# A change to a kernel

A Trainium2 kernel in raw Bass. Each change is traced through the code before it is run; then its result is given, and at the end why.

## The inputs

From the reference program:

~~~python
D_MODEL = 1024
BATCH = 1
SEQ = 256
DEPTH = 1
HEAD_DIM = 64
DA_HEADS = 4
DA_QK = DA_HEADS * 2 * HEAD_DIM
DA_V = DA_HEADS * 2 * HEAD_DIM
NA_HEADS = 8
NA_W = NA_HEADS * HEAD_DIM
GRID_W = 64
NA_ROWS = 8
NA_COLS = 16
Q_BLOCK = 128
D_FF = int(math.ceil(8 * D_MODEL / 3 / 256) * 256)
IN_COLS = 2 * DA_QK + DA_V + 3 * NA_W + 2 * D_MODEL
EPS = 1e-6
NEG = -1e30
MLA_HEADS = 8
MLA_NOPE_DIM = 64
MLA_ROPE_DIM = 32
MLA_QK_DIM = MLA_NOPE_DIM + MLA_ROPE_DIM
MLA_V_DIM = 64
MLA_WIDTH = MLA_HEADS * MLA_V_DIM
MLA_Q_RANK = 384
MLA_KV_RANK = 256
ROPE_THETA = 10000.0
GLA_HEADS = 4
GLA_DV = D_MODEL // 2
GLA_DK = GLA_DV // 2
GLA_HEAD_K = GLA_DK // GLA_HEADS
GLA_HEAD_V = GLA_DV // GLA_HEADS
GLA_GATE_RANK = 16
GLA_GATE_TAU = 16.0
GLA_CHUNK = 64
D_FF_2 = -(-8 * D_MODEL // (3 * 256)) * 256
NORM_EPS = 1e-6
IN_SIZES = (MLA_Q_RANK, MLA_KV_RANK, MLA_ROPE_DIM,
            GLA_DK, GLA_DK, GLA_DV, GLA_GATE_RANK, GLA_DV,
            D_MODEL, D_MODEL)
def setup_inputs(seed=0):
    out = dict(first_inputs(seed))
    for name, value in second_inputs(seed + 1).items():
        if name != "x":
            out[name + "_2"] = value
    return out
def setup_inputs(seed=0):
    import zlib
    import numpy as np
    out = dict(_drawn_inputs(seed))
    spreads = {}
    factors = {'subln_w': 3.056,
     'rpb': 2.714,
     'post_mix_w': 2.982,
     'pre_ffn_w': 3.124,
     'post_ffn_w': 4.538,
     'ln_mix_2': 6.456,
     'mla_norm_cq_2': 8.0,
     'mla_norm_ckv_2': 8.0,
     'gla_b_gate_2': 6.942,
     'gla_norm_2': 8.0,
     'ln_ffn_2': 16.566,
     'final_norm_2': 8.075}
    for name, (base, spread) in spreads.items():
        noise = np.random.default_rng([zlib.crc32(name.encode()), seed]).standard_normal(out[name].shape)
        drawn = base * np.exp(spread * noise) if base else spread * noise
        out[name] = __import__('jax').numpy.asarray(drawn.astype(out[name].dtype))
    for name, factor in factors.items():
        out[name] = (out[name] * factor).astype(out[name].dtype)
    return out
~~~

## The kernel

This version passes the check below. Parts that the changes do not touch are left out, as marked.

~~~python
import math
from contextlib import ExitStack
import concourse.bass as bass
from concourse import mybir
F32 = mybir.dt.float32
F32R = mybir.dt.float32r
BF16 = mybir.dt.bfloat16
I32 = mybir.dt.int32
U32 = mybir.dt.uint32
ALU = mybir.AluOpType
ACT = mybir.ActivationFunctionType
AX = mybir.AxisListType
P = 128
SEQ = 256
TOKS = SEQ // P
D = 1024
KD = D // P
D_FF = 2816
KF = D_FF // P
EPS = 1e-6
FAR = 1e30
BIG = 3e38
DA_HEADS, NA_HEADS, HD = 4, 8, 64
GRID, NA_ROWS, NA_COLS = 64, 8, 16
RPB_ROW, RPB_HEAD = 2 * NA_COLS - 1, (2 * NA_ROWS - 1) * (2 * NA_COLS - 1)
RPB_SPAN = 5 * RPB_ROW + GRID
MLA_H, NOPE, ROPE, MLA_QK, MLA_V = 8, 64, 32, 96, 64
Q_RANK, KV_RANK = 384, 256
GLA_H, GLA_DK, GLA_DV, GLA_CHUNK = 4, 64, 128, 64
LEVELS = (32, 16, 8, 4, 2, 1)
GAIN_COLS = {"pre_mix_w": (0, 8), "pre_ffn_w": (8, 8), "ln_mix_2": (16, 8), "ln_ffn_2": (24, 8),
             "mla_norm_cq_2": (32, 3), "mla_norm_ckv_2": (35, 2), "subln_w": (37, 1), "gla_norm_2": (38, 1)}
N_GAIN = 39
RING = 9
TILED = ("na", "mla")
PIECES = (slice(0, 512), slice(512, 768), slice(768, 1024))
SUPER = [
# ... lines 38 to 63 left out
SC = {s[0]: s for s in SUPER}
# ... lines 65 to 78 left out
PER = {"up5": 2, "up25": 2, "gla_qk": 2}
def banks(name):
    if name in ("up5", "up25"):
        return ((512, 0),)
    return ((384, 0), (304, 384)) if name == "latent" else tuple((p[2], p[3]) for p in SC[name][3])
FIRST, UNITS = {}, []
# ... lines 85 to 87 left out
def unit_of(name, kt):
    return FIRST[name] + kt // PER.get(name, 1)
def last_strip(name, kt):
    return (kt + 1) % PER.get(name, 1) == 0
def width_of(name):
    return sum(p[2] for p in SC[name][3])
def strips(u):
    name, kt = UNITS[u]
    w = width_of(name)
    return [(kt + j, j * w, w) for j in range(PER.get(name, 1))]
def loads(u):
    name, kt = UNITS[u]
    out = []
    for m, c, w, d in sorted(SC[name][3], key=lambda p: p[3]):
        if out and out[-1][0] == m and out[-1][2] + out[-1][3] == c:
            out[-1][3] += w
        else:
            out.append([m, kt, c, w, d])
    return out
def timeline(last=None):
    out = []
    def do(*step):
        return ("do",) + step
# ... lines 111 to 123 left out
    def run(name, sizes, after={}, halves=False):
# ... lines 125 to 144 left out
        after = {(1, 0): [do("ffn_turn", f"{up}5", t) for t in range(TOKS)]}
# ... lines 146 to 182 left out
    FIRST_OF = ("share", "q_b_turn", "k_b_turn", "pv", "da_out", "heads_out", "pair", "turn_p", "combine", "score",
# ... lines 184 to 238 left out
def program(nc, known, last, ins, out):
# ... lines 240 to 242 left out
    with ctx:
        def tick(name, key=None, by=1):
            if name not in sems:
                sems[name] = ctx.enter_context(nc.semaphore(name))
            counts[name] = counts.get(name, 0) + by
            marks[name, key] = counts[name]
            return sems[name], by
        def at(name, key=None):
            if name not in sems:
                sems[name] = ctx.enter_context(nc.semaphore(name))
            return sems[name], known.get((name, key), 1) if known else 1
        def last_of(name):
            return sems[name], counts[name]
        def sb(name, shape, dtype=F32, scope=ctx):
            return scope.enter_context(nc.sbuf_tensor(name, shape, dtype))
# ... lines 258 to 261 left out
        row = sb("row", [P, TOKS, D])
# ... lines 263 to 269 left out
        after = sb("sum_after", [P, P])
# ... lines 271 to 282 left out
        dchunk = sb("chunk_decay", [P, 2, 4])
        def sb1(name, shape, dtype=F32):
            return sb(name, shape, dtype, att1)
        with ExitStack() as att1:
            qaT = sb1("q_a_T", [P, DA_HEADS, SEQ])
            kaT = sb1("k_a_T", [P, DA_HEADS, SEQ])
            va = sb1("v_a", [P, TOKS, 512])
            qbT = sb1("q_b_T", [P, 4, SEQ])
            kbT = sb1("k_b_T", [P, 4, SEQ])
            vb = sb1("v_b", [P, TOKS, 512])
            T1 = sb1("probs_1", [P, 2, 512])
            PT1 = sb1("probs_T_1", [P, 2, 512])
# ... lines 295 to 300 left out
        with ExitStack() as s:
# ... lines 302 to 309 left out
            ED = sb("level_decay", [P, 2, SEQ], F32, s)
            QE = sb("level_decay_2", [P, 2, SEQ], F32, s)
            gz, EDs = QE, (ED, QE, gl)
            AC = sb("gla_attn_parts", [P, 2, 4, GLA_CHUNK], F32, s)
            AT = sb("gla_attn_T", [P, TOKS, 2, 2, 2, GLA_CHUNK], F32, s)
            ST = sb("gla_states", [P, 3, 2, GLA_DV], F32, s)
        with ExitStack() as s:
            gb2 = sb("gates_b2", [P, TOKS, D], F32, s)
            qmT = sb("q_latent_T", [MLA_QK, MLA_H, SEQ], F32, s)
            kmT = sb("k_latent_T", [MLA_QK, MLA_H, SEQ], F32, s)
            T2 = sb("probs_2", [P, 2, 512], F32, s)
            PT2 = sb("probs_T_2", [P, 2, 512], F32, s)
        with ExitStack() as s:
            fT = [sb("f_high", [P, KF - KD, SEQ], F32R, s), sb("f_low", [P, KF - KD, SEQ], F32R, s)]
            fe = sb("silu_tmp", [P, TOKS, 512], F32, s)
        with ExitStack() as s:
            sb("three_groups", [P, 8960], F32, s)
            ga2 = sb("gates_a2", [P, TOKS, D], F32, s)
            sil = sb("silu_og", [P, TOKS, 512], F32, s)
            klr = sb("k_rope_gate_lr", [P, TOKS, ROPE + 16], F32, s)
            kr = klr[:, :, 0:ROPE].rearrange("p t (a d) -> p t a d", a=2)
            lrT = sb("gate_lr_T", [80, P], F32, s)
# ... lines 332 to 337 left out
        acc = ctx.enter_context(nc.psum_tensor("acc", [P, 4, 512], F32))
        aux = [ctx.enter_context(nc.psum_tensor(f"aux{i}", [P, 512], F32)) for i in range(4)]
        def acc_of(t):
            return acc[:, 2 * t:2 * t + 2, :]
        free_col = [0]
        cols = {}
        def stat(key, n=1):
            if key not in cols:
                cols[key] = free_col[0]
                free_col[0] += n
                assert free_col[0] <= 256
            return stats[:, cols[key]:cols[key] + n]
        def operand(name, kt):
            if name in ("branch_a", "mla_o"):
                return yT, kt
            if name in ("branch_b", "gla_o"):
                return yT, 4 + kt
            if name == "uq":
                return yT, kt
            if name == "ukv":
                return yT, 3 + kt
            if name in ("down", "down2"):
                return (yT, kt) if kt < KD else (fT, kt - KD)
            return hT, kt
        OPERAND_READY = {"qk_a": "mix", "branch_a": "y_da", "branch_b": "y_na", "out": "merged", "up0": "ffn",
                         "latent": "mix2", "uq": "latent", "ukv": "latent", "gla_o": "y_gla", "mla_o": "y_mla",
                         "out2": "merged2", "up20": "ffn2"}
        TURN_READY = {"ffn": ("residual", "out"), "mix2": ("residual", "down"), "ffn2": ("residual", "out2")}
# ... lines 366 to 393 left out
        def ahead_of(i, early=0.0):
            n = used_before[i]
            while n < n_units and due[n] <= when[i] + early:
                n += 1
            return n
        names = [s_[0] for s_ in SUPER if FIRST[s_[0]] < n_units]
        def slot_free(u):
            name, kt = UNITS[u]
            return ("mm_done", (name, TOKS - 1)) if kt + PER.get(name, 1) == SC[name][2] else ("weights_used", u)
        def att_q(kind, hb, i):
            qt, n = divmod(i, 4)
            s_ = slice(qt * P, qt * P + P)
            if kind == "mla":
                return qmT[:, 2 * n + hb, s_]
            return (qaT if kind == "da" else qbT)[hb * HD:hb * HD + HD, n, s_]
        def att_k(kind, hb, i):
            qt, n = divmod(i, 4)
            if kind == "mla":
                return kmT[:, 2 * n + hb, 0:(qt + 1) * P]
            return (kaT if kind == "da" else kbT)[hb * HD:hb * HD + HD, n, :]
        def att_keys(kind, i):
            return (i // 4 + 1) * P if kind == "mla" else SEQ
        def paired(kind, i):
            return kind == "mla" and i < 4
        def first_col(kind, i, hb):
            return 256 * (i % 2) + 128 * hb if paired(kind, i) else 256 * hb
        bank_of, busy_until = {}, [-1] * 4
# ... lines 421 to 424 left out
        for i, st in enumerate(steps):
# ... lines 426 to 448 left out
            elif kind in ("score", "turn_y", "q_b_turn", "k_b_turn"):
# ... lines 450 to 452 left out
                busy_until[b] = last_use["mla", a[1] | 1 if paired(*a) else a[1]] if kind == "score" else i
        def scores(kind, i, hb):
            if kind == "mla":
                c = first_col(kind, i, hb)
                return aux[bank_of[kind, i]][:, c:c + att_keys(kind, i)]
            return aux[bank_of[kind, i - i % 2 + hb]][:, i % 2 * 256:i % 2 * 256 + SEQ]
# ... lines 459 to 462 left out
        def _(sp):
            dram = ins
            def load_x(t):
                sp.dma_start(x[:, t, :], dram["x"][0, t * P:(t + 1) * P, :]).then_inc(*tick(f"x_loaded{t}", None, 16))
            def bc(ap, n=P):
                return ap.to_broadcast([n, ap.shape[-1]]) if ap.shape[0] == 1 else ap
            def load_small(dst, src, key):
                sp.dma_start(dst, src).then_inc(*tick("small_loaded", key, 16))
            def weights(u):
                name = UNITS[u][0]
# ... lines 473 to 477 left out
                for m, kt, c, w, d in loads(u):
                    src = dram[SC[name][1][m]][0, kt * P:(kt + n) * P, c:c + w].rearrange("(j p) c -> p j c", p=P)
                    dst = tile[:, :, d:d + w]
                    if n == 1:
                        dst, src = dst[:, 0, :], src[:, 0, :]
                    sp.dma_start(dst, src).then_inc(*tick(f"raw_loaded{slot}", u, 16))
            load_x(0)
            load_x(1)
# ... lines 486 to 529 left out
        def _(act):
# ... lines 531 to 552 left out
            def turned_high(key, bank, n, dst, kt0, t, scale=1.0):
                act.wait_ge(*at("turned", key))
                nc.scalar.activation(dst[0][:, kt0:kt0 + n, t * P:(t + 1) * P],
                                     aux[bank][:, 0:n * P].rearrange("p (k s) -> p k s", k=n), ACT.Copy,
                                     scale=scale).then_inc(*tick("turned_high", key))
            def sum_squares(src, junk, key):
                nc.scalar.activation(junk, src, ACT.Square, accum_out=stat(("ss", key))).then_inc(
                    *tick("sumsq", key))
            def pre_norm(tag, t):
                sum_squares(x[:, t, :], row[:, t, :], (tag, t))
            def scaled(key, t):
                act.wait_ge(*at("rstd", (key, t)))
                return stat(("rstd", (key, t)))
            def take(name, t):
# ... lines 567 to 614 left out
                elif name == "ukv":
                    act.wait_ge(*at("rstd", ("ckv", t)))
                    nc.scalar.activation(
                        ktm[:, t, :, 0:NOPE].rearrange("p (b h) d -> p b h d", b=2),
                        acc_of(t).rearrange("p b (h d) -> p b h d", d=P)[:, :, :, 0:NOPE], ACT.Copy,
                        scale=stat(("rstd", ("ckv", t)))).then_inc(*tick("acc_act", (name, t)))
                elif name == "down2":
                    act.wait_ge(*at("residual", (name, t, 1)))
# ... lines 623 to 626 left out
            def take_half(name, t, b):
                c = PIECES[b]
                if b < 2:
                    act.wait_ge(*at("residual", (name, t, b)))
                    sum_squares(x[:, t, c], fe[:, b, 0:c.stop - c.start], ("final", t, b))
                else:
                    act.wait_ge(*at("vec", ("final_gained", b)))
                    nc.scalar.activation(row[:, t, 640:D], row[:, t, 640:D], ACT.Copy,
                                         scale=scaled("final", t)).then_inc(*tick("normed_right"))
                    act.wait_ge(*at("normed_right"))
                    act.dma_start(out[0, t * P:(t + 1) * P, 640:D], row[:, t, 640:D])\
                        .then_inc(*tick("stored_right", None, 16))
            GAIN = {"ffn": ("down", "post_ffn_w"), "mix2": ("final", "final_norm_2")}
            def step(kind, *a):
# ... lines 641 to 663 left out
                elif kind == "qk_a_turn":
                    t, = a
                    act.wait_ge(*at("turned", ("qk_a", t, 1)))
                    nc.scalar.activation(kaT[:, :, t * P:(t + 1) * P],
                                         aux[2 * t + 1][:, :].rearrange("p (k s) -> p k s", k=4), ACT.Copy)\
                        .then_inc(*tick("turned_out", ("k_a", t)))
                elif kind == "q_b_turn":
                    t, = a
                    act.wait_ge(*at("turned", ("q_b", t)))
                    nc.scalar.activation(qbT[:, :, t * P:(t + 1) * P],
                                         aux[bank_of["q_b", t]][:, :].rearrange("p (k s) -> p k s", k=4),
                                         ACT.Copy, scale=-HD ** -0.5).then_inc(*tick("turned_out", ("q_b", t)))
                elif kind == "k_b_turn":
                    t, = a
                    act.wait_ge(*at("turned", ("k_b", t)))
                    nc.scalar.activation(kbT[:, :, t * P:(t + 1) * P],
                                         aux[bank_of["k_b", t]][:, :].rearrange("p (k s) -> p k s", k=4), ACT.Copy)\
                        .then_inc(*tick("turned_out", ("k_b", t)))
                elif kind == "score":
                    kind, i = a
                    n = att_keys(kind, i)
                    T = probs[kind]
# ... lines 686 to 692 left out
                elif kind == "turn_p" and paired(a[0], a[1]):
# ... lines 694 to 700 left out
                    nc.scalar.activation(
                        probs_T[kind].rearrange("p i (h n) -> p i h n", h=2)[:, :, :, 0:P],
                        aux[bank_of[kind, i]].rearrange("p (i h n) -> p i h n", i=2, h=2), ACT.Copy)\
                        .then_inc(*tick("turned_out", ("p", kind, i)))
                elif kind == "turn_p":
                    kind, i = a
# ... lines 707 to 711 left out
                    nc.scalar.activation(
                        probs_T[kind][:, i % 2, 0:w * 256].rearrange("p (h n) -> p h n", h=w)[:, :, 0:n],
                        aux[bank_of[kind, i]][:, 0:w * 256].rearrange("p (h n) -> p h n", h=w)[:, :, 0:n], ACT.Copy)\
                        .then_inc(*tick("turned_out", ("p", kind, i)))
                elif kind == "da_out":
                    i, = a
# ... lines 718 to 729 left out
                elif kind == "heads_out" and a[0] in TILED:
                    kind, i = a
                    qt, n = divmod(i, 4)
                    if paired(kind, i):
# ... lines 734 to 737 left out
                        nc.scalar.activation(yT[0][:, n - 1:n + 1, qt * P:(qt + 1) * P],
                                             aux[bank_of[kind, i]][:, 0:2 * P].rearrange("p (k s) -> p k s", k=2),
                                             ACT.Copy).then_inc(*tick("turned_high", ("heads", kind, i)))
                        return
                    act.wait_ge(*at("pv_done", (kind, i)))
                    nc.scalar.activation(yT[0][:, {"na": 4, "mla": 0}[kind] + n, qt * P:(qt + 1) * P],
                                         aux[bank_of[kind, i]][:, 0:P], ACT.Copy)\
                        .then_inc(*tick("turned_high", ("heads", kind, i)))
                elif kind == "turn_y":
                    kind, t = a
# ... lines 748 to 758 left out
                elif kind == "gla_qk_turn":
                    t, = a
                    act.wait_ge(*at("turned", ("gla_qk", t)))
                    for T, c, s in ((gqT, 0, GLA_DK ** -0.5), (gkT, 256, 1.0)):
                        i = nc.scalar.activation(T[:, :, t * P:(t + 1) * P],
                                                 aux[2 + t][:, c:c + 256].rearrange("p (k s) -> p k s", k=2),
                                                 ACT.Copy, scale=s)
                    i.then_inc(*tick("turned_out", ("gla_qk", t)))
                elif kind == "gate_lr_turn":
                    t, = a
                    act.wait_ge(*at("turned", ("lr", t)))
                    nc.scalar.activation(lrT[64 * t:64 * t + 16, :], aux[2 - t][0:16, 0:P], ACT.Copy)\
                        .then_inc(*tick("turned_out", ("lr", t)))
                elif kind == "decay_logits":
                    act.wait_ge(*at("vec", "abs_z"))
# ... lines 774 to 812 left out
                elif kind == "mla_turn":
                    t, = a
                    for b in range(4):
                        act.wait_ge(*at("turned", ("mla", t, b)))
                        dst = (qmT, kmT)[b // 2]
                        nc.scalar.activation(dst[:, 4 * (b % 2):4 * (b % 2) + 4, t * P:(t + 1) * P],
                                             aux[b][0:MLA_QK, :].rearrange("p (k s) -> p k s", k=4), ACT.Copy)\
                            .then_inc(*tick("turned_out", ("mla", t, b)))
            def load_gains(name):
                c, n = GAIN_COLS[name]
                src = ins[name].rearrange("a (n p) -> (a n) p", p=P)
                act.dma_start(grow[c:c + n, :], src).then_inc(
                    *tick("first_gain" if c == 0 else "gain_rows", None, 16))
# ... lines 826 to 849 left out
        def _(pe):
# ... lines 851 to 853 left out
            def operand_key(tag, t):
                if tag.startswith("y_"):
                    return ("y", tag[2:], t)
                return (tag, t, 1)
            def fill(n):
                for _ in range(n):
                    nc.tensor.transpose(aux[2][:, 0:P], ident[:, :], ident[:, :])
            def fill_zeros(n):
                for _ in range(n):
                    nc.tensor.matmul(aux[2][:, 0:P], row[:, 0, 0:P], row[:, 0, 0:P], start=True, stop=True)
            def into(bank):
                if bank in reader:
                    pe.wait_ge(*at(*reader[bank]))
            def turn(key, bank, tiles, read):
                into(bank)
                for n, src in enumerate(tiles):
                    w = src.shape[-1]
                    i = nc.tensor.transpose(aux[bank][0:w, n * P:(n + 1) * P], src, ident[:, :])
                i.then_inc(*tick("turned", key))
                reader[bank] = read
            def slices(ap, n):
                return [ap[:, k * P:(k + 1) * P] for k in range(n)]
            ACC_READ = {"qk_a": ("acc_act",), "v_a_q_b": ("acc_act", "acc_vec"), "k_b_v_b": ("acc_act", "acc_vec"),
                        "gate_a2": ("acc_act",), "gate_b2": ("acc_act",), "gla_qk": ("acc_act",),
                        "uq": ("acc_act",), "ukv": ("acc_act", "acc_vec")}
            NORMED = ("mix", "merged", "ffn", "mix2", "merged2", "ffn2")
            def first_products():
                def passes(t, lhs, w):
                    for b in range(2):
                        c = slice(512 * b, 512 * b + 512)
                        if t == 0 and lhs is hT[0]:
                            pe.wait_ge(*at("high_ready" if w is hi else "low_ready", (0, 0) if b else "left"))
                        i = nc.tensor.matmul(acc[:, 2 * t + b, :], lhs[:, 0, t * P:(t + 1) * P], w[:, 0, c],
                                             start=(lhs is hT[0] and w is hi), stop=False)
                    return i
                pe.wait_ge(*at("turned_high_vec", "mix_first"))
                passes(0, hT[0], hi)
                pe.wait_ge(*at("turned_low", "mix_first"))
                passes(0, hT[1], hi)
                step("norm_turn", "mix", 1, 0)
# ... lines 894 to 969 left out
            def step(kind, *a):
# ... lines 971 to 995 left out
                elif kind == "qk_a_turn":
                    t, = a
                    pe.wait_ge(*at("acc_act", ("qk_a", t)))
                    for b, r in ((0, ("vec", ("q_a", t))), (1, ("turned_out", ("k_a", t)))):
                        turn(("qk_a", t, b), 2 * t + b, slices(row[:, t, 512 * b:512 * b + 512], 4), r)
                elif kind in ("q_b_turn", "k_b_turn"):
                    t, = a
                    pe.wait_ge(*at("acc_act", ("v_a_q_b" if kind == "q_b_turn" else "k_b_v_b", t)))
                    turn((kind[:3], t), bank_of[kind[:3], t], slices(row[:, t, 0:512], 4),
                         ("turned_out", (kind[:3], t)))
                elif kind == "pair":
                    kind, j = a
                    if j == 0:
                        if kind == "da":
                            pe.wait_ge(*at("vec", ("q_a", 1)))
                            pe.wait_ge(*at("turned_out", ("k_a", 1)))
                        else:
                            pe.wait_ge(*at("turned_out", ("k_b", 1)))
                    for hb in range(2):
                        into(bank_of[kind, 2 * j + hb])
                    for i in (2 * j, 2 * j + 1):
                        for hb in range(2):
                            m = nc.tensor.matmul(scores(kind, i, hb), att_q(kind, hb, i), att_k(kind, hb, i),
                                                 start=True, stop=True)
                            if i % 2:
                                m.then_inc(*tick("scored", (kind, i)))
                        if i % 2 == 0:
                            marks["scored", (kind, i)] = counts.get("scored", 0) + 2
                    for hb in range(2):
                        reader[bank_of[kind, 2 * j + hb]] = ("logits", (kind, 2 * j + 1))
                elif kind == "score":
                    kind, i = a
                    if kind != "mla":
                        return
                    if i == 0:
                        pe.wait_ge(*at("turned_out", ("mla", 1, 3)))
                    bank = bank_of[kind, i]
                    wait_pair = paired(kind, i) and i % 2 == 0
                    if wait_pair or not paired(kind, i):
                        into(bank)
                    for hb in range(2):
                        m = nc.tensor.matmul(scores(kind, i, hb), att_q(kind, hb, i),
                                             att_k(kind, hb, i), start=True, stop=True)
                    if wait_pair:
                        marks["scored", (kind, i)] = counts.get("scored", 0) + 1
                        return
                    m.then_inc(*tick("scored", (kind, i)))
                    reader[bank] = ("logits", (kind, i))
                elif kind == "turn_p":
                    kind, i = a
                    T = probs[kind]
# ... lines 1047 to 1063 left out
                elif kind == "pv":
                    kind, i = a
                    qt, n = divmod(i, 4)
                    pe.wait_ge(*at("turned_out", ("p", kind, i)))
                    if i == 0:
                        v, s = {"da": (va, ("acc_vec", ("v_a_q_b", 1))), "na": (vb, ("acc_vec", ("k_b_v_b", 1))),
# ... lines 1070 to 1211 left out
                elif kind == "mla_turn":
# ... lines 1213 to 1216 left out
                    for b in range(4):
                        src = (row[:, t, 0:768].rearrange("p (h d) -> p h d", h=MLA_H), ktm[:, t, :, :])[b // 2]
                        turn(("mla", t, b), b, [src[:, 4 * (b % 2) + n, :] for n in range(4)],
                             ("turned_out", ("mla", t, b)))
            pe.wait_ge(*at("vec", "zeros"))
            fill_zeros(7)
            pe.wait_ge(*at("pool", "ident"))
            pe.wait_ge(*at("first_gain"))
            nc.tensor.transpose(aux[3][:, 0:KD], grow[0:KD, :], ident[0:KD, 0:KD]).then_inc(*tick("gains_turned", 0))
            reader[3] = ("gains", 0)
            for st in steps:
# ... lines 1228 to 1235 left out
        def _(dve):
# ... lines 1237 to 1259 left out
            def then(i):
                i.then_inc(*tick("vec_chain"))
                dve.wait_ge(*last_of("vec_chain"))
            def signal(i, name, key, wait=False):
                i.then_inc(*tick(name, key))
                if wait:
                    dve.wait_ge(*last_of(name))
            def turned_low(key, bank, n, dst, kt0, t, scale=1.0):
                dve.wait_ge(*at("turned_high", key))
                s = slice(t * P, (t + 1) * P)
                nc.vector.scalar_tensor_tensor(dst[1][:, kt0:kt0 + n, s],
                                               aux[bank][:, 0:n * P].rearrange("p (k s) -> p k s", k=n), scale,
                                               dst[0][:, kt0:kt0 + n, s].bitcast(F32), ALU.mult, ALU.subtract)\
                    .then_inc(*tick("turned_low", key))
            def first_strips(k, bank, key):
                high, low = (part[:, k:k + 2, 0:P] for part in hT)
                src = aux[bank][:, 0:2 * P].rearrange("p (k s) -> p k s", k=2)
                dve.wait_ge(*at("turned", key))
                signal(nc.vector.tensor_copy(high, src), "turned_high_vec", key, True)
                nc.vector.tensor_tensor(low, src, high.bitcast(F32), ALU.subtract).then_inc(*tick("turned_low", key))
            def scaled(key, t):
                dve.wait_ge(*at("rstd", (key, t)))
                return stat(("rstd", (key, t)))
            def bcast(ap, n):
                return ap.rearrange("p (k o) -> p k o", o=1).to_broadcast([P, ap.shape[1], n])
            def residual(name, t, c, b):
                src = aux[0][:, 0:256] if b == 2 else acc[:, 2 * t + b, :]
                signal(nc.vector.tensor_tensor(x[:, t, c], src, x[:, t, c], ALU.add), "residual", (name, t, b))
# ... lines 1288 to 1397 left out
            def step(kind, *a):
# ... lines 1399 to 1417 left out
                    signal(nc.vector.tensor_tensor(nbias[:, :, n, :], far, w, ALU.subtract), "vec", ("bias", n))
# ... lines 1419 to 1423 left out
                    signal(nc.vector.tensor_scalar(lam[:, 2:3], lam[:, 2:3], -(0.8 - 0.6), None, ALU.add), "vec",
                           "lambda", True)
# ... lines 1426 to 1440 left out
                elif kind == "qk_a_turn":
                    t, = a
                    dve.wait_ge(*at("turned", ("qk_a", t, 0)))
                    signal(nc.vector.tensor_tensor(
                        qaT[:, :, t * P:(t + 1) * P], aux[2 * t][:, :].rearrange("p (k s) -> p k s", k=4),
                        bcast(stat("q_scale", 4), P), ALU.mult), "vec", ("q_a", t))
                elif kind == "score":
                    kind, i = a
                    qt, n = divmod(i, 4)
                    T = probs[kind]
                    keys = att_keys(kind, i)
                    dve.wait_ge(*at("scored", (kind, i)))
                    if kind == "na" and i == 0:
                        dve.wait_ge(*at("vec", ("bias", 5)))
                    if kind == "mla" and i == 0:
                        dve.wait_ge(*at("pool", "causal"))
                    if i >= 2:
                        dve.wait_ge(*at("turned", ("p", kind, i - 2)))
                    elif kind == "na":
                        dve.wait_ge(*at("turned", ("p", "da", 6 + i)))
# ... lines 1461 to 1473 left out
                elif kind == "combine":
                    i, = a
                    T = T1[:, i % 2, :]
# ... lines 1477 to 1486 left out
                elif kind == "da_heads":
                    qt, = a
                    dve.wait_ge(*at("rstd", ("da", qt)))
                    o = ob1[:, qt, :].rearrange("p (h d) -> p h d", h=4)
                    signal(nc.vector.tensor_tensor(o, row[:, qt, 512:1024].rearrange("p (h d) -> p h d", h=4),
                                                   bcast(stat(("rstd", ("da", qt)), 4), P), ALU.mult),
                           "vec", ("y", "da", qt))
                elif kind == "share":
# ... lines 1495 to 1497 left out
                    T = probs[kind][:, i % 2, :]
# ... lines 1499 to 1505 left out
                elif kind == "heads_out" and a[0] in TILED:
                    kind, i = a
                    qt, n = divmod(i, 4)
                    if paired(kind, i):
                        if i % 2 == 0:
                            return
                        s = slice(qt * P, (qt + 1) * P)
                        dve.wait_ge(*at("turned_high", ("heads", kind, i)))
                        nc.vector.tensor_tensor(yT[1][:, n - 1:n + 1, s], aux[bank_of[kind, i]][:, 0:2 * P]
                                                .rearrange("p (k s) -> p k s", k=2),
                                                yT[0][:, n - 1:n + 1, s].bitcast(F32), ALU.subtract)\
                            .then_inc(*tick("turned_low", ("heads", kind, i)))
                        if n == 3:
                            marks["turned_low", ("y", kind, qt)] = counts["turned_low"]
                        return
                    dve.wait_ge(*at("turned_high", ("heads", kind, i)))
                    k, s = {"na": 4, "mla": 0}[kind] + n, slice(qt * P, (qt + 1) * P)
                    nc.vector.tensor_tensor(yT[1][:, k, s], aux[bank_of[kind, i]][:, 0:P], yT[0][:, k, s].bitcast(F32),
                                            ALU.subtract).then_inc(*tick("turned_low", ("heads", kind, i)))
                    if n == 3:
                        marks["turned_low", ("y", kind, qt)] = counts["turned_low"]
# ... lines 1527 to 1547 left out
                elif kind == "rotate":
# ... lines 1549 to 1554 left out
                    A = rt[:, 0, :, :, :].rearrange("p h a d -> p h (a d)")
                    B = rt[:, 1, :, :, :].rearrange("p h a d -> p h (a d)")
# ... lines 1557 to 1564 left out
                    signal(nc.vector.tensor_copy(ktm[:, t, :, NOPE:MLA_QK], k), "vec", ("k_rotated", t))
# ... lines 1566 to 1589 left out
                elif kind == "gla_keys":
                    n, = a
                    m = LEVELS[n]
                    if n == 0:
                        dve.wait_ge(*at("turned_out", ("gla_qk", TOKS - 1)))
                    dve.wait_ge(*at("act", ("level_exp", n)))
                    e, k, q = (T.rearrange("p f (b s) -> p (f b) s", s=2 * m) for T in (EDs[n % 3], gkT, gqT))
# ... lines 1597 to 1652 left out
                    sq = gqk[:, t, :].rearrange("p (h d) -> p h d", h=4)
                    signal(nc.vector.tensor_reduce(stat(("ss", ("gla", t)), 4), sq, AX.X, ALU.add),
                           "sumsq_vec", ("gla", t))
                elif kind == "gla_heads":
                    t, = a
                    dve.wait_ge(*at("gla_scale", t))
                    for h in range(GLA_H):
# ... lines 1660 to 1706 left out
            def then(i):
                i.then_inc(*tick("pool_chain"))
                pool.wait_ge(*last_of("pool_chain"))
            def done(i, name, key):
                i.then_inc(*tick(name, key))
                pool.wait_ge(*last_of(name))
            def rstd(sem, key, n, width=1):
                pool.wait_ge(*at(sem, key))
                ms = stat(("ms", key), width)
                then(g.tensor_scalar(ms, stat(("ss", key), width), 1.0 / n, EPS, ALU.mult, ALU.add))
                done(g.tensor_tensor(stat(("rstd", key), width), ms, half[:, 0:width], ALU.pow), "rstd", key)
            def halves(key, square):
                r, h = stat(("rstd", key)), stat(("half", key))
                done(g.tensor_scalar(h, r, 0.5, 0.0, ALU.mult, ALU.add), "half", key)
                if square:
                    done(g.tensor_tensor(stat(("half_square", key)), h, r, ALU.mult), "half_square", key)
            def latent_rstd(key, n):
                t = key[1]
                pool.wait_ge(*at("sumsq", key))
                ms, ev = stat(("ms", key)), stat(("eps", ("mix2", t)))
                then(g.tensor_scalar(ms, stat(("ss", key)), 1.0 / n, 0.0, ALU.mult, ALU.add))
                then(g.tensor_tensor(ms, ms, ev, ALU.add))
                done(g.tensor_tensor(stat(("rstd", key)), ms, half[:, 0:1], ALU.pow), "rstd", key)
                if key[0] == "cq":
                    done(g.tensor_scalar(stat(("minus", key)), stat(("rstd", key)), -1.0, 0.0, ALU.mult, ALU.add),
                         "minus_cq", t)
            def take(name, t):
                if name in ("out", "down"):
                    rstd("sumsq", ("post_" + name, t), D)
                elif name == "latent":
                    latent_rstd(("cq", t), Q_RANK)
                    latent_rstd(("ckv", t), KV_RANK)
                elif name == "down2":
                    rstd("sumsq", ("final", t), D)
            def take_half(name, t, b):
                key = ("final", t)
                if b < 2:
                    pool.wait_ge(*at("sumsq", ("final", t, b)))
                    part = stat(("part", key))
                    done(g.tensor_scalar(part, stat(("ss", ("final", t, b))), 1.0 / D, part if b else EPS,
                                         ALU.mult, ALU.add), "half_mean", t)
                else:
                    pool.wait_ge(*at("sumsq_vec", key))
                    done(g.tensor_tensor(stat(("rstd", key)), stat(("ms", key)), half[:, 0:1], ALU.pow), "rstd", key)
# ... lines 1751 to 1803 left out
                    done(g.tensor_tensor(stat(("scale", ("gla", t)), 4), stat(("rstd", ("gla", t)), 4),
                                         r.to_broadcast([P, 4]), ALU.mult), "gla_scale", t)
# ... lines 1806 to 1836 left out
_INS = ['x', 'pre_mix_w', 'w_in', 'b_gate', 'lambda_q1', 'lambda_k1', 'lambda_q2', 'lambda_k2', 'subln_w', 'rpb',
# ... lines 1838 to 1841 left out
LAST = 2
def kernel(**inputs):
# ... lines 1844 to 1848 left out
    for _ in range(2):
        nc = _bacc.Bacc("TRN2", target_bir_lowering=False, num_devices=1)
        arrays, args = {}, {}
        for name in _INS:
# ... lines 1853 to 1857 left out
            args[name] = nc.dram_tensor(f"in_{name}_dram", a.shape, _mybir.dt.from_np(a.dtype),
                                        kind="ExternalInput").ap()
        out = nc.dram_tensor("out_0_dram", (1, SEQ, D), _mybir.dt.float32, kind="ExternalOutput").ap()
# ... lines 1861 to 1864 left out
~~~

## The check

Each version is built for the chip and then run in the instruction-level simulator with its race detector on. The run must end, and the outputs must be finite and agree with the reference within bounds. A version can fail by a data race, a semaphore race, a deadlock, NaN or inf, wrong values, a read of memory that it has not written, or a refusal by the build. The simulator fills memory that was never written with NaN and refuses most reads of bytes that still belong to an earlier tile.

## Change 1, to the kernel above

~~~diff
--- before.py
+++ after.py
@@ -284,11 +284,11 @@
         def sb1(name, shape, dtype=F32):
             return sb(name, shape, dtype, att1)
         with ExitStack() as att1:
-            qaT = sb1("q_a_T", [P, DA_HEADS, SEQ])
-            kaT = sb1("k_a_T", [P, DA_HEADS, SEQ])
+            qaT = [sb1(f"q_a_{part}", [P, DA_HEADS, SEQ], F32R) for part in ("high", "low")]
+            kaT = [sb1(f"k_a_{part}", [P, DA_HEADS, SEQ], F32R) for part in ("high", "low")]
             va = sb1("v_a", [P, TOKS, 512])
-            qbT = sb1("q_b_T", [P, 4, SEQ])
-            kbT = sb1("k_b_T", [P, 4, SEQ])
+            qbT = [sb1(f"q_b_{part}", [P, 4, SEQ], F32R) for part in ("high", "low")]
+            kbT = [sb1(f"k_b_{part}", [P, 4, SEQ], F32R) for part in ("high", "low")]
             vb = sb1("v_b", [P, TOKS, 512])
             T1 = sb1("probs_1", [P, 2, 512])
             PT1 = sb1("probs_T_1", [P, 2, 512])
@@ -315,17 +315,17 @@
             ST = sb("gla_states", [P, 3, 2, GLA_DV], F32, s)
         with ExitStack() as s:
             gb2 = sb("gates_b2", [P, TOKS, D], F32, s)
-            qmT = sb("q_latent_T", [MLA_QK, MLA_H, SEQ], F32, s)
-            kmT = sb("k_latent_T", [MLA_QK, MLA_H, SEQ], F32, s)
-            T2 = sb("probs_2", [P, 2, 512], F32, s)
+            qmT = [sb(f"q_latent_{part}", [MLA_QK, MLA_H, SEQ], F32R, s) for part in ("high", "low")]
+            kmT = [sb(f"k_latent_{part}", [MLA_QK, MLA_H, SEQ], F32R, s) for part in ("high", "low")]
             PT2 = sb("probs_T_2", [P, 2, 512], F32, s)
         with ExitStack() as s:
             fT = [sb("f_high", [P, KF - KD, SEQ], F32R, s), sb("f_low", [P, KF - KD, SEQ], F32R, s)]
             fe = sb("silu_tmp", [P, TOKS, 512], F32, s)
         with ExitStack() as s:
-            sb("three_groups", [P, 8960], F32, s)
+            sb("three_groups", [P, 11264], F32, s)
             ga2 = sb("gates_a2", [P, TOKS, D], F32, s)
-            sil = sb("silu_og", [P, TOKS, 512], F32, s)
+            sil = sb("silu_og_probs_2", [P, TOKS, 512], F32, s)
+            T2 = sil
             klr = sb("k_rope_gate_lr", [P, TOKS, ROPE + 16], F32, s)
             kr = klr[:, :, 0:ROPE].rearrange("p t (a d) -> p t a d", a=2)
             lrT = sb("gate_lr_T", [80, P], F32, s)
@@ -400,17 +400,17 @@
         def slot_free(u):
             name, kt = UNITS[u]
             return ("mm_done", (name, TOKS - 1)) if kt + PER.get(name, 1) == SC[name][2] else ("weights_used", u)
-        def att_q(kind, hb, i):
+        def att_q(kind, hb, i, part=0):
             qt, n = divmod(i, 4)
             s_ = slice(qt * P, qt * P + P)
             if kind == "mla":
-                return qmT[:, 2 * n + hb, s_]
-            return (qaT if kind == "da" else qbT)[hb * HD:hb * HD + HD, n, s_]
-        def att_k(kind, hb, i):
+                return qmT[part][:, 2 * n + hb, s_]
+            return (qaT if kind == "da" else qbT)[part][hb * HD:hb * HD + HD, n, s_]
+        def att_k(kind, hb, i, part=0):
             qt, n = divmod(i, 4)
             if kind == "mla":
-                return kmT[:, 2 * n + hb, 0:(qt + 1) * P]
-            return (kaT if kind == "da" else kbT)[hb * HD:hb * HD + HD, n, :]
+                return kmT[part][:, 2 * n + hb, 0:(qt + 1) * P]
+            return (kaT if kind == "da" else kbT)[part][hb * HD:hb * HD + HD, n, :]
         def att_keys(kind, i):
             return (i // 4 + 1) * P if kind == "mla" else SEQ
         def paired(kind, i):
@@ -664,19 +664,19 @@
                 elif kind == "qk_a_turn":
                     t, = a
                     act.wait_ge(*at("turned", ("qk_a", t, 1)))
-                    nc.scalar.activation(kaT[:, :, t * P:(t + 1) * P],
+                    nc.scalar.activation(kaT[0][:, :, t * P:(t + 1) * P],
                                          aux[2 * t + 1][:, :].rearrange("p (k s) -> p k s", k=4), ACT.Copy)\
                         .then_inc(*tick("turned_out", ("k_a", t)))
                 elif kind == "q_b_turn":
                     t, = a
                     act.wait_ge(*at("turned", ("q_b", t)))
-                    nc.scalar.activation(qbT[:, :, t * P:(t + 1) * P],
+                    nc.scalar.activation(qbT[0][:, :, t * P:(t + 1) * P],
                                          aux[bank_of["q_b", t]][:, :].rearrange("p (k s) -> p k s", k=4),
                                          ACT.Copy, scale=-HD ** -0.5).then_inc(*tick("turned_out", ("q_b", t)))
                 elif kind == "k_b_turn":
                     t, = a
                     act.wait_ge(*at("turned", ("k_b", t)))
-                    nc.scalar.activation(kbT[:, :, t * P:(t + 1) * P],
+                    nc.scalar.activation(kbT[0][:, :, t * P:(t + 1) * P],
                                          aux[bank_of["k_b", t]][:, :].rearrange("p (k s) -> p k s", k=4), ACT.Copy)\
                         .then_inc(*tick("turned_out", ("k_b", t)))
                 elif kind == "score":
@@ -814,10 +814,10 @@
                     t, = a
                     for b in range(4):
                         act.wait_ge(*at("turned", ("mla", t, b)))
-                        dst = (qmT, kmT)[b // 2]
+                        dst = (qmT, kmT)[b // 2][0]
                         nc.scalar.activation(dst[:, 4 * (b % 2):4 * (b % 2) + 4, t * P:(t + 1) * P],
                                              aux[b][0:MLA_QK, :].rearrange("p (k s) -> p k s", k=4), ACT.Copy)\
-                            .then_inc(*tick("turned_out", ("mla", t, b)))
+                            .then_inc(*tick("turned_high", ("mla", t, b)))
             def load_gains(name):
                 c, n = GAIN_COLS[name]
                 src = ins[name].rearrange("a (n p) -> (a n) p", p=P)
@@ -996,29 +996,30 @@
                 elif kind == "qk_a_turn":
                     t, = a
                     pe.wait_ge(*at("acc_act", ("qk_a", t)))
-                    for b, r in ((0, ("vec", ("q_a", t))), (1, ("turned_out", ("k_a", t)))):
+                    for b, r in ((0, ("vec", ("q_a", t))), (1, ("vec", ("k_a_low", t)))):
                         turn(("qk_a", t, b), 2 * t + b, slices(row[:, t, 512 * b:512 * b + 512], 4), r)
                 elif kind in ("q_b_turn", "k_b_turn"):
                     t, = a
                     pe.wait_ge(*at("acc_act", ("v_a_q_b" if kind == "q_b_turn" else "k_b_v_b", t)))
                     turn((kind[:3], t), bank_of[kind[:3], t], slices(row[:, t, 0:512], 4),
-                         ("turned_out", (kind[:3], t)))
+                         ("vec", (kind[:3] + "_low", t)))
                 elif kind == "pair":
                     kind, j = a
                     if j == 0:
                         if kind == "da":
                             pe.wait_ge(*at("vec", ("q_a", 1)))
-                            pe.wait_ge(*at("turned_out", ("k_a", 1)))
+                            pe.wait_ge(*at("vec", ("k_a_low", 1)))
                         else:
-                            pe.wait_ge(*at("turned_out", ("k_b", 1)))
+                            pe.wait_ge(*at("vec", ("k_b_low", 1)))
                     for hb in range(2):
                         into(bank_of[kind, 2 * j + hb])
                     for i in (2 * j, 2 * j + 1):
-                        for hb in range(2):
-                            m = nc.tensor.matmul(scores(kind, i, hb), att_q(kind, hb, i), att_k(kind, hb, i),
-                                                 start=True, stop=True)
-                            if i % 2:
-                                m.then_inc(*tick("scored", (kind, i)))
+                        for n, (pq, pk) in enumerate(((0, 0), (1, 0), (0, 1))):
+                            for hb in range(2):
+                                m = nc.tensor.matmul(scores(kind, i, hb), att_q(kind, hb, i, pq), att_k(kind, hb, i, pk),
+                                                     start=(n == 0), stop=(n == 2))
+                                if i % 2 and n == 2:
+                                    m.then_inc(*tick("scored", (kind, i)))
                         if i % 2 == 0:
                             marks["scored", (kind, i)] = counts.get("scored", 0) + 2
                     for hb in range(2):
@@ -1027,15 +1028,16 @@
                     kind, i = a
                     if kind != "mla":
                         return
-                    if i == 0:
-                        pe.wait_ge(*at("turned_out", ("mla", 1, 3)))
+                    if i % 4 == 0:
+                        pe.wait_ge(*at("turned_low", ("mla", i // 4, 3)))
                     bank = bank_of[kind, i]
                     wait_pair = paired(kind, i) and i % 2 == 0
                     if wait_pair or not paired(kind, i):
                         into(bank)
                     for hb in range(2):
-                        m = nc.tensor.matmul(scores(kind, i, hb), att_q(kind, hb, i),
-                                             att_k(kind, hb, i), start=True, stop=True)
+                        for n, (pq, pk) in enumerate(((0, 0), (1, 0), (0, 1))):
+                            m = nc.tensor.matmul(scores(kind, i, hb), att_q(kind, hb, i, pq), att_k(kind, hb, i, pk),
+                                                 start=(n == 0), stop=(n == 2))
                     if wait_pair:
                         marks["scored", (kind, i)] = counts.get("scored", 0) + 1
                         return
@@ -1217,7 +1219,7 @@
                     for b in range(4):
                         src = (row[:, t, 0:768].rearrange("p (h d) -> p h d", h=MLA_H), ktm[:, t, :, :])[b // 2]
                         turn(("mla", t, b), b, [src[:, 4 * (b % 2) + n, :] for n in range(4)],
-                             ("turned_out", ("mla", t, b)))
+                             ("turned_low", ("mla", t, b)))
             pe.wait_ge(*at("vec", "zeros"))
             fill_zeros(7)
             pe.wait_ge(*at("pool", "ident"))
@@ -1441,9 +1443,28 @@
                 elif kind == "qk_a_turn":
                     t, = a
                     dve.wait_ge(*at("turned", ("qk_a", t, 0)))
+                    s = slice(t * P, (t + 1) * P)
                     signal(nc.vector.tensor_tensor(
-                        qaT[:, :, t * P:(t + 1) * P], aux[2 * t][:, :].rearrange("p (k s) -> p k s", k=4),
-                        bcast(stat("q_scale", 4), P), ALU.mult), "vec", ("q_a", t))
+                        qaT[0][:, :, s], aux[2 * t][:, :].rearrange("p (k s) -> p k s", k=4),
+                        bcast(stat("q_scale", 4), P), ALU.mult), "vec", ("q_a_high", t), True)
+                    for n in range(4):
+                        i = nc.vector.scalar_tensor_tensor(
+                            qaT[1][:, n, s], aux[2 * t][:, n * P:(n + 1) * P], -HD ** -0.5 * 4.0 ** (n + 1),
+                            qaT[0][:, n, s].bitcast(F32), ALU.mult, ALU.subtract)
+                    i.then_inc(*tick("vec", ("q_a", t)))
+                    dve.wait_ge(*at("turned_out", ("k_a", t)))
+                    nc.vector.tensor_tensor(kaT[1][:, :, s], aux[2 * t + 1][:, :].rearrange("p (k s) -> p k s", k=4),
+                                            kaT[0][:, :, s].bitcast(F32), ALU.subtract)\
+                        .then_inc(*tick("vec", ("k_a_low", t)))
+                elif kind in ("q_b_turn", "k_b_turn"):
+                    t, = a
+                    s = slice(t * P, (t + 1) * P)
+                    dst, scale = (qbT, -HD ** -0.5) if kind == "q_b_turn" else (kbT, 1.0)
+                    dve.wait_ge(*at("turned_out", (kind[:3], t)))
+                    nc.vector.scalar_tensor_tensor(
+                        dst[1][:, :, s], aux[bank_of[kind[:3], t]][:, :].rearrange("p (k s) -> p k s", k=4), scale,
+                        dst[0][:, :, s].bitcast(F32), ALU.mult, ALU.subtract)\
+                        .then_inc(*tick("vec", (kind[:3] + "_low", t)))
                 elif kind == "score":
                     kind, i = a
                     qt, n = divmod(i, 4)
@@ -1454,6 +1475,7 @@
                         dve.wait_ge(*at("vec", ("bias", 5)))
                     if kind == "mla" and i == 0:
                         dve.wait_ge(*at("pool", "causal"))
+                        dve.wait_ge(*at("vec", ("y", "gla", 1)))
                     if i >= 2:
                         dve.wait_ge(*at("turned", ("p", kind, i - 2)))
                     elif kind == "na":
@@ -1653,6 +1675,15 @@
                     sq = gqk[:, t, :].rearrange("p (h d) -> p h d", h=4)
                     signal(nc.vector.tensor_reduce(stat(("ss", ("gla", t)), 4), sq, AX.X, ALU.add),
                            "sumsq_vec", ("gla", t))
+                elif kind == "mla_turn":
+                    t, = a
+                    for b in range(4):
+                        dve.wait_ge(*at("turned_high", ("mla", t, b)))
+                        high, low = (part[:, 4 * (b % 2):4 * (b % 2) + 4, t * P:(t + 1) * P]
+                                     for part in (qmT, kmT)[b // 2])
+                        nc.vector.tensor_tensor(low, aux[b][0:MLA_QK, :].rearrange("p (k s) -> p k s", k=4),
+                                                high.bitcast(F32), ALU.subtract)\
+                            .then_inc(*tick("turned_low", ("mla", t, b)))
                 elif kind == "gla_heads":
                     t, = a
                     dve.wait_ge(*at("gla_scale", t))
~~~

### Trace

1. Hunks in order.
 - SBUF: `qaT`, `kaT`, `qbT`, `kbT`, `qmT`, `kmT` become F32R high/low pairs; `T2` becomes an alias of `sil`; the `three_groups` placeholder grows from 8960 to 11264 words.
 - `att_q`, `att_k`: gain `part`.
 - ACT: the turns write part 0, and `mla_turn` ticks `turned_high` instead of `turned_out`.
 - PE: banks get later readers, each score becomes three matmuls, and the MLA wait becomes `("mla", i // 4, 3)` on `turned_low`.
 - DVE: new low-part writes for q_a, k_a, q_b, k_b and MLA, plus a wait on `("y", "gla", 1)` before the first MLA logits.

2. Placeholder size. Per partition, gb2 is 2*1024*4 = 8192 bytes, each of the four latent parts is 8*256*4 = 8192, and PT2 is 4096. The sum is 45056 = 11264*4, so `ga2` starts exactly where the largest group ends. The fT group is 2*14336 + 4096 = 32768 and fits. The GLA group fitted in 35840 under the passing placeholder. No group reaches into `ga2` or `sil`.

3. Total space. att1 gains four buffers of 4096 bytes, 16 KiB; the second overlay gains 9216 bytes. The two scopes share addresses, so the peak rises by at most 16 KiB. Lines 258-282, 295-300 and 332-337 are left out, so the total cannot be formed and space remains a residual risk.

4. Can the new MLA layout overwrite live GLA data? The printed GLA tail is ED 2048, QE 2048, AC 2048, AT 4096, ST 3072 = 13312 bytes. If 35840 is the GLA group's size, ED starts at 22528, AT covers 28672-32768 and ST 32768-35840. New offsets are q high 8192-16384, q low 16384-24576, k high 24576-32768, k low 32768-40960, PT2 to 45056. If so, k high now covers QE, AC and AT; k low covers ST.

5. The ordering for step 4. ACT writes k high only after `act.wait_ge(*at("turned", ("mla", t, b)))`, which PE raises. The Trainium skill's TensorE page states that matmuls complete in program order, so PE reads of AT and ST issued before that turn are complete. The old q and k already covered 8192-24576, with every head's columns touched at t = 0, so that earlier layout already needed GLA tiles there retired by `mla_turn`. DVE writes of k low follow `turned_high`, which follows PE. The timeline and the intervening GLA steps are left out; the printed lines show no reversal.

6. T2 over `sil`. The shapes agree: both [P, 2, 512]. Could the first MLA logits overwrite the SiLU values before `gla_heads` reads them? The DVE score step waits for `("vec", ("y", "gla", 1))` at i = 0, the completion mark that the name gives to the last GLA head product. If that product came later in DVE order the wait would hang; step 5's layout evidence places it earlier. The marking line itself is left out.

7. q_a low. DVE writes high with `signal(..., "vec", ("q_a_high", t), True)`, so its own wait closes the read-after-write before four low operations. For n = 0 the scalar is -0.125*4 = -0.5; for n = 3 it is -32. These are exact powers of two, so multiply then subtract gives the residue provided `q_scale` holds the same values. The filling of `q_scale` is left out. The last low operation carries `("q_a", t)`; the Trainium skill calls the DVE queue strict FIFO, so the earlier three precede it.

8. k_a, q_b and k_b low. DVE waits for `turned_out` of the same tile before reading the bank and the high part, so ACT and DVE do not read one PSUM bank together. PE records `("vec", ("k_a_low", t))` or `(kind[:3] + "_low", t)` as reader, so its next write through `into` comes after both. The q_b scale -0.125 and the k_b scale 1.0 match ACT's. At j = 0 the NA pair waits only for `k_b_low` 1: `q_b_low` shares the `vec` counter and its bank wait. Does q_b precede k_b on DVE? The step list is left out, but the old `turned_out` wait on `("k_b", 1)` relied on the same order.

9. MLA low. For t = 0, b = 0..3, ACT raises `turned_high`, DVE subtracts the high part and raises `turned_low`. PE at t = 1 meets each bank's reader `turned_low ("mla", 0, b)` through `turn`. Every printed tick of `turned_high` and of `turned_low` is on a compute instruction of one engine, so increments cannot stand in for each other there. Whether a left-out line still names the old `turned_out` MLA key cannot be seen.

10. Weaker MLA wait. Score i = 0..3 uses qt = 0: queries 0-127 and keys 0-127, all from t = 0, covered by `("mla", 0, 3)`. At i = 4, qt = 1 and keys reach 256, and the wait is `("mla", 1, 3)`. The score bank itself still goes through `into`, so a t = 1 turn in that bank is finished. i = 5..7 follow in PE order. No operand is read early.

11. Accumulation. In a pair, hb = 0 and hb = 1 use different banks, since `scores` indexes `bank_of[kind, i - i % 2 + hb]`. For even i, n = 0, 1, 2 run with start, none, stop in columns 0-255; the odd i then starts in 256-511, after the even group is finished. The skill's PSUM page says `first_mm` clears written-bits and leaves data, so the finished half survives. MLA runs n inside hb, so its groups in one bank also do not interleave. Different row tiles at partitions 0 and 64 write different banks, which avoids the row-tile collision.

12. Counts. In a pair only odd i with n == 2 increments, once per hb, giving 2; the even mark is `counts.get("scored", 0) + 2`, the same value. MLA increments once after the last hb, and the even paired mark is +1. Thresholds agree.

13. Operands and numbers. Both matmul sides are F32R, at K = 64 or 96 and at most 256 columns, inside one bank. F32R tiles written by ACT and DVE and read through `.bitcast(F32)` follow the form of `turned_low`. High*high + low*high + high*low drops only low*low. DVE reads one PSUM input and one SBUF input per instruction, within the PSUM input rule.

14. Forecast. The riskiest new access is k high and k low over GLA's AT and ST; it is closed by ACT waiting on PE's `turned` and by PE order. The residual risks are total space, `q_scale` and left-out users of the old MLA mark. Nothing printed yields a certain fault, so a pass is expected.

Verdict before the run: it passes the check (chance of passing: 73 in 100).

### Result

The version passed the check. It also gave the right result on a Trainium2 chip.

## Why change 1 passed

A near version failed with a data race:

~~~text
RaceCondition: Single-core race (core 0)
WRITE(silu_og_probs_2) without proper synchronization with prior op READ(silu_og_probs_2) which is DVE instruction #540, but this WRITE is only synchronized with DVE instructions through #536.
[cut]
~~~

From that version to this one:

~~~diff
--- before.py
+++ after.py
@@ -1476,4 +1476,5 @@
                     if kind == "mla" and i == 0:
                         dve.wait_ge(*at("pool", "causal"))
+                        dve.wait_ge(*at("vec", ("y", "gla", 1)))
                     if i >= 2:
                         dve.wait_ge(*at("turned", ("p", kind, i - 2)))
~~~

The easiest place to break is the alias `T2 = sil`. In the kernel before the change `T2` was its own buffer, `probs_2`, so the first MLA logits could not land on the SiLU values. Now `T2` and `silu_og_probs_2` are the same bytes, and the old waits of the score step (`scored`, `causal`) do not cover all the reads of the GLA heads.

The added line `dve.wait_ge(*at("vec", ("y", "gla", 1)))`, under `if kind == "mla" and i == 0:`, is the only line that differs from the near version. Without it the message names a WRITE of `silu_og_probs_2` not synchronized with a READ by DVE instruction #540, covered only through #536. The READ is likely in `gla_heads` and the WRITE likely in the MLA score step; the message prints neither line, and both bodies are partly left out. If the writer is also DVE, queue order alone did not satisfy the detector: a semaphore wait was needed.

The rule comes from the message: a write over bytes that an earlier compute instruction reads needs a wait or an explicit drain that covers that read. The VectorE skill page measures only a read after a write on one engine, not this write after a read. The near version's effect on a chip was not run.

Neither run contradicts the other new orderings, such as `turned_low` and `k_a_low`.

The trace in hindsight. Step 6 decided it: it asked whether the first MLA logits overwrite the SiLU values, and closed on the added wait. Step 14 nevertheless ranked "k high and k low over GLA's AT and ST" as riskiest, while the near version broke at the `sil` alias. Step 6's order of the GLA mark rested on "step 5's layout evidence", which does not reach `gla_heads`; the result, not that evidence, settles that no hang occurs. Steps 3, 5, 7, 8 and 9 leaned on left-out lines. The result settles the space total and the q_b before k_b order, and shows no harm from the values in `q_scale` or from any leftover user of the old MLA mark. The recounted sizes agree: 45056 = 11264*4, 13312, 9216.

To carry over. When a change makes one buffer an alias of another, find the last reader of the old contents and the semaphore wait that puts the first new write after it, even where both may run on the same engine.
